# A change to a kernel

A Trainium2 kernel in raw Bass. Each change is traced through the code before it is run; then its result is given, and at the end why.

## The inputs

From the reference program:

~~~python
D_MODEL = 1024
BATCH = 1
SEQ = 256
DEPTH = 1
DEC_BATCH = 8
DEC_SEQ = 8
PAST_LEN = 256
PAGE_SIZE = 128
MLSTM_HEADS = 4
MLSTM_HEAD_DIM = D_MODEL // MLSTM_HEADS
MLSTM_WIDTH = MLSTM_HEADS * MLSTM_HEAD_DIM
MLSTM_CHUNK = 128
FOX_HEADS = 8
FOX_HEAD_DIM = D_MODEL // FOX_HEADS
FOX_WIDTH = FOX_HEADS * FOX_HEAD_DIM
Q_BLOCK = 128
N_GROUPS = 4
EXPERTS_PER_GROUP = 8
N_EXPERTS = N_GROUPS * EXPERTS_PER_GROUP
TOP_K_IN_GROUP = 2
D_EXPERT = D_MODEL // 4
RMS_EPS = 1e-6
SPLIT_SIZES = (MLSTM_WIDTH, MLSTM_WIDTH, MLSTM_WIDTH, MLSTM_WIDTH, MLSTM_HEADS, MLSTM_HEADS,
               FOX_WIDTH, FOX_WIDTH, FOX_WIDTH, FOX_HEADS, D_MODEL, D_MODEL)
N_IN = sum(SPLIT_SIZES)
kernel_name = "hybrid_mlstm_fox_hmoe_step"
~~~

The reference program's inputs, by name, type and shape:

~~~text
x_prompt: float32 [1, 256, 1024]
x_sample: float32 [8, 8, 1024]
cache_k: float32 [1, 20, 128, 8, 128]
cache_v: float32 [1, 20, 128, 8, 128]
cache_lf: float32 [1, 20, 128, 8]
state_C: float32 [1, 8, 4, 256, 256]
state_n: float32 [1, 8, 4, 256]
state_m: float32 [1, 8, 4]
page_table: int32 [8, 2]
norm1_g: float32 [1, 1024]
w_in: float32 [1, 1024, 9232]
b_igate: float32 [1, 4]
b_fgate_mlstm: float32 [1, 4]
b_fgate_fox: float32 [1, 8]
mlstm_norm_g: float32 [1, 4, 256]
q_norm_g: float32 [1, 128]
k_norm_g: float32 [1, 128]
w_branch_mlstm: float32 [1, 1024, 1024]
w_branch_fox: float32 [1, 1024, 1024]
w_out: float32 [1, 1024, 1024]
norm2_g: float32 [1, 1024]
w_router_group: float32 [1, 1024, 4]
b_router_group: float32 [1, 4]
w_router_expert: float32 [1, 1024, 32]
b_router_expert: float32 [1, 32]
w_gate: float32 [1, 32, 1024, 256]
w_up: float32 [1, 32, 1024, 256]
w_down: float32 [1, 32, 256, 1024]
~~~

## The kernel

This version passes the check below. Parts that the changes do not touch are left out, as marked.

~~~python
from contextlib import ExitStack
import concourse.bass as bass
from concourse import mybir
ALU = mybir.AluOpType
ACT = mybir.ActivationFunctionType
AX_X = mybir.AxisListType.X
F32 = mybir.dt.float32
F32R = mybir.dt.float32r
I32 = mybir.dt.int32
U32 = mybir.dt.uint32
P = 128
D = 1024
KC = D // P
TP, BS, TS = 256, 8, 8
NS = BS * TS
# ... lines 16 to 18 left out
HM, DM = 4, 256
DE = DM + 1
# ... lines 21 to 37 left out
CAP = 64
# ... lines 39 to 45 left out
DIAG = TS * HF + TS
# ... lines 47 to 51 left out
    def after(section, chunk, unit, n=0):
# ... lines 53 to 100 left out
    def __call__(self, ins, event=None):
# ... lines 102 to 105 left out
def hybrid_step(nc, A, O):
    AT = stages()
    fill, count = {}, {b: 0 for b in range(8)}
    for c in range(NCH):
        for u in range(units_of(c)):
            for st in AT[c, u]:
                for b in banks_of(st):
                    fill[st, b] = count[b]
                    count[b] += 1
    ctx = ExitStack()
    with ctx:
        handles = {}
        def sem(name):
            if name not in handles:
                handles[name] = ctx.enter_context(nc.semaphore(name))
            return handles[name]
        FW, RW = 33360, 19456
        fm = ctx.enter_context(nc.sbuf_tensor("fm", [P, FW], F32))
# ... lines 124 to 131 left out
        bank = [ctx.enter_context(nc.psum_tensor(f"bank{b}", [P, 512], F32)) for b in range(8)]
# ... lines 133 to 142 left out
        ident, ones, before = take(128), take(128), take(128)
        base_masks = top[0]
        low = fm[:, base_masks:base_masks + CW]
        upto, last, maskT, mask, after = take(128), take(128), take(128), take(128), take(128)
        negs = take(256)
        upto8, maskT8, mask8, last8 = take(64), take(64), take(64), take(64)
        e8, blk8, first8, maskHT = take(64), take(8), take(8), take(8)
# ... lines 150 to 157 left out
        ew = cube(take(48), 3)
# ... lines 159 to 166 left out
        vx01 = take(2 * HM * DE).rearrange("p (t h e) -> p t h e", t=2, h=HM)
# ... lines 168 to 170 left out
        vx2 = cube(take(HM * DE), HM)
        base_x = top[0]
        Cx = take(HM * 2 * DE).rearrange("p (h c e) -> p h c e", h=HM, c=2)
        Cin = [cube(take(2 * DE), 2) for _ in range(3)]
        Cout = [cube(take(2 * DE), 2) for _ in range(2)] + \
            [cube(fm[:, base_gb + KC * NT + 2 * DE * i:base_gb + KC * NT + 2 * DE * (i + 1)], 2) for i in range(NCOUT - 2)]
        W = take(3 * HM * P).rearrange("p (t h s) -> p t h s", t=3, h=HM)
        base_num = top[0]
        num = cube(take(HM * DE), HM)
        qm = take(2 * BS * DIAG)
        SW = [take(128) for _ in range(2)]
        kw = [take(DM) for _ in range(2)]
        kwm = [take(DM) for _ in range(2)]
        inter = take(DE)
# ... lines 185 to 259 left out
        def kM(t, h):
            return kM01[:, t, DM * h:DM * (h + 1)] if t < 2 else kM2[0:NS, DM * h:DM * (h + 1)]
        def vx(t, h, w=DE):
            return vx01[:, t, h, 0:w] if t < 2 else vx2[0:NS, h, 0:w]
# ... lines 264 to 296 left out
        def _(sp):
# ... lines 298 to 309 left out
            for c in range(RAW1, NCH):
                sp.wait_ge(sem("split_done"), c - RAW1 + 1)
                sp.dma_start(raw[c % RAW1], A["w_dense"][c]).then_inc(sem(f"raw_in{c % RAW1}"), 16)
                for u in range(units_of(c - 2)):
                    for kind, h, b in AT[c - 2, u]:
                        if kind == "SB":
# ... lines 316 to 318 left out
                            sp.dma_start(Cin[n % 3], A["state_C"][b, h]).then_inc(sem(f"cin_in{n % 3}"), 16)
# ... lines 320 to 383 left out
        def _(pool):
            g = Steps(pool, sem("pool_step"))
            def tri(dst, n, value, fillv, pattern, cm, base=0, op=ALU.is_ge):
                g(nc.gpsimd.affine_select(out=dst, in_=dst, compare_op=op, fill=fillv, base=base,
# ... lines 388 to 421 left out
            const(blk8[0:q, :], 1.0)
            tri(blk8[0:q, :], 8, 0, 0.0, [[-TS, BS]], 1)
            tri(blk8[0:q, :], 8, 0, 0.0, [[TS, BS]], -1, TS - 1)
            const(first8[0:q, :], 1.0)
            tri(first8[0:q, :], 8, 0, 0.0, [[-TS, BS]], 1, 0, op=ALU.is_equal)
            g(nc.gpsimd.memset(vx01[:, :, :, DM:DE], 1.0))
            g(nc.gpsimd.memset(vx2[0:q, :, DM:DE], 1.0))
            nc.gpsimd.memset(mprev[:, 0, :], 0.0).then_inc(sem("consts"), 1)
            def pe_past(st):
                b = banks_of(st)[-1]
                pool.wait_ge(sem(f"bank_full{b}"), fill[st, b] + 1)
# ... lines 433 to 487 left out
            def run_experts(base, total, table, rows):
                def packed(v, u, before=None):
# ... lines 490 to 496 left out
                    nc.gpsimd.tensor_tensor(small[0:1, 91:92], small[0:1, 93:94], small[0:1, 93:94], ALU.add)
                    nc.gpsimd.tensor_tensor(dst[:, :, CAP:2 * CAP], src, dst[:, :, 0:CAP], ALU.subtract)\
                        .then_inc(sem("e_packed"), 1)
                def step(i, u, v, left):
# ... lines 501 to 503 left out
                    pool.dma_start(rows[bass.ds((v - base) * CAP, CAP), :], yrow[64 * (u % 2):64 * (u % 2) + CAP, :])\
# ... lines 505 to 513 left out
            def gather(rows, places):
                for t in range(3):
                    for k in range(2):
                        idx = places[0:ROWS[t], 2 * t + k:2 * t + k + 1].bitcast(U32)
                        pool.indirect_dma_start(gat[2 * t + k][0:ROWS[t], :], None, rows,
# ... lines 519 to 533 left out
        def _(act):
            s = Steps(act, sem("act_step"))
            A_ = nc.scalar.activation
            def got(st, b):
                act.wait_ge(sem(f"bank_full{b}"), fill[st, b] + 1)
            def pe_past(st):
                b = banks_of(st)[-1]
                act.wait_ge(sem(f"bank_full{b}"), fill[st, b] + 1)
            def done(ins, b):
                s(ins, sem(f"bank_free{b}"))
            def split_hi(c):
# ... lines 545 to 547 left out
                s(A_(pair[c % 2][0], cube(raw[c % RAW1], KC), ACT.Copy), sem("hi_done"))
            def evac(c, u):
# ... lines 550 to 553 left out
                    for i in range(NCOUT):
                        act.wait_ge(sem(f"cout_out{i}"), 16 * (HM * BS // NCOUT))
                b = (n0 + u) % NRING
                if u == 2:
                    act.wait_ge(sem("unit_full"), n0 + u + 1)
                    if n_low(c):
                        act.wait_ge(sem("low_added"), n_low(c))
                    s(A_(low[0:NS, :], bank[b][NS:2 * NS, 0:CW], ACT.Copy), sem("low_taken"))
                    if sec != "out":
                        act.wait_ge(sem("low_added"), n_low(c) + 1)
                        s(A_(small[0:1, 95:96], small[0:1, 95:96], ACT.Copy), sem("unit_free_a"))
                    return
                if sec in ("bm", "bf", "out"):
                    return
                act.wait_ge(sem("unit_full"), n0 + u + 1)
                if sec in BY_FEATURE:
                    src, j = bank[b][:, 0:NT], 2 * cc + u
                    if sec == "mk":
                        ins = A_(kT[:, j, :], src, ACT.Copy, scale=DM ** -0.5)
                    elif sec == "mq":
                        ins = A_(qT[:, j, :], src, ACT.Copy)
                    else:
                        ins = A_({"mo": sgm, "ga": sga, "gb": sgb}[sec][:, j, :], src, ACT.Sigmoid)
                else:
                    r = ROWS[u]
                    src = bank[b][0:r, 0:CW]
                    if sec == "mv":
                        ins = A_(vx(u, cc, DM), src, ACT.Copy)
                    else:
                        ins = A_({"fk": fk, "fq": fq, "fv": fv}[sec][0:r, u, CW * cc:CW * (cc + 1)], src, ACT.Copy)
                s(ins, sem("unit_free_a"))
            for t in range(3):
                r = ROWS[t]
                act.wait_ge(sem(f"x_in{t}"), 16)
                s(A_(fm[0:r, base_gb:base_gb + D], xt[0:r, t, :], ACT.Square, accum_out=small[0:r, t:t + 1]), sem("x_squared"))
            act.wait_ge(sem("x_var"), 1)
            s(A_(small[:, 6:9], small[:, 3:6], ACT.Sqrt), sem("x_rooted"))
            split_hi(0)
            for n in range(6):
                t, half = n // 2, n % 2
                act.wait_ge(sem("xT_full"), n + 1)
                r = ROWS[t]
                s(A_(r1[0][:, 4 * half:4 * half + 4, TILE0[t]:TILE0[t] + r],
                     cube(bank[3 + n % 2][:, :], 4)[:, :, 0:r], ACT.Copy), sem("xT_hi"))
            split_hi(1)
            s(A_(samp[:, :, 0:NS], r1[0][:, :, TP:NT], ACT.Copy), sem("samp_hi"))
            def gate_exps():
                act.wait_ge(sem("gate_abs"), 1)
                s(A_(lf, cum, ACT.Exp, scale=-1.0))
# ... lines 603 to 608 stand in the diff
                    s(A_(ew, ew, ACT.Exp), sem("gate_exp"))
                    for t in range(3):
                        r = ROWS[t]
                        for h in range(HM):
                            ins = A_(W[0:r, t, h, 0:r], W[0:r, t, h, 0:r], ACT.Exp, bias=aa[0:r, t, h:h + 1])
                            if (t, h) == (2, HM - 1):
                                s(ins, sem("gate_W"))
            def KT(st):
                t = st[1]
                for i, b in enumerate((6, 7)):
                    got(st, b)
                    dst = kM01[:, t, 512 * i:512 * (i + 1)] if t < 2 else kM2[0:NS, 512 * i:512 * (i + 1)]
                    done(A_(dst, bank[b][0:ROWS[t], 0:512], ACT.Copy), b)
            def P1(st):
                _, c, h = st
                n = c * HM + h
                if n == 0:
                    act.wait_ge(sem("gate_exp"), 1)
                if n >= 2:
                    pe_past(("P2", (n - 2) // HM, (n - 2) % HM))
                s(A_(kw[n % 2], kM(c, h), ACT.Copy, scale=ew[:, c, 8 + h:9 + h]), sem("kw_ready"))
            def take_inter(st, c, h, n):
                got(st, 5)
                r = ROWS[c]
                if n >= 1:
                    act.wait_ge(sem("inter_used"), n)
                ins = A_(inter[0:r, :], bank[5][0:r, 0:DE], ACT.Copy, scale=ew[0:r, c, h:h + 1])
                done(ins, 5)
            def P2(st):
                _, c, h = st
                if c == 1:
                    take_inter(st, c, h, h)
            def F1(st):
                t = st[1]
                r = ROWS[t]
                act.wait_ge(sem("num_full"), HM * (t + 1))
                for h in range(HM):
                    s(A_(hv[0:r, 0:DM], num[0:r, h, 0:DM], ACT.Square, accum_out=small[0:r, 20 + h:21 + h]))
                s(A_(small[0:r, 24:28], small[0:r, 20:24], ACT.Copy), sem("num_squared"))
                act.wait_ge(sem("num_var"), t + 1)
                s(A_(small[0:r, 36:40], small[0:r, 32:36], ACT.Sqrt), sem("num_rooted"))
            def F2(st):
                t = st[1]
                r = ROWS[t]
                for i, b in enumerate((6, 7)):
                    act.wait_ge(sem("hv_full"), 2 * t + i + 1)
                    s(A_(r2[0][:, 4 * i:4 * i + 4, TILE0[t]:TILE0[t] + r], cube(hv, 4)[:, :, 0:r], ACT.Copy),
                      sem("ha_hi"))
            def SA(st):
# ... lines 658 to 672 stand in the diff
                src = (fk, fq)[w]
                n = 3 * w + t
                if n >= 1:
                    act.wait_ge(sem("sq_summed"), n)
                s(A_(sqt[0:r, :], src[0:r, t, :], ACT.Square), sem("squared"))
                act.wait_ge(sem("qk_var"), n + 1)
                s(A_(small[0:r, 60:68], small[0:r, 52:60], ACT.Sqrt), sem("qk_rooted"))
            def N2(st):
                _, w, t = st
                r = ROWS[t]
                for i, b in enumerate((6, 7)):
                    got(st, b)
                    ins = A_((fkT, fqT)[w][:, 4 * i:4 * i + 4, TILE0[t]:TILE0[t] + r],
                             cube(bank[b][:, :], 4)[:, :, 0:r], ACT.Copy)
                    done(ins, b)
                    s(A_(small[0:1, 95:96], small[0:1, 95:96], ACT.Copy), sem("t_copied"))
            def FP1(st):
                h = st[1]
                act.wait_ge(sem("fp_max"), h + 1)
                if h >= 1:
                    pe_past(("FP2", h - 1, 0))
                s(A_(Pp[:, 0:128], sS[:, 0:128], ACT.Exp, bias=small[:, 42:43], accum_out=small[:, 44:45]))
                s(A_(Pp[:, 128:384], sS[:, 128:384], ACT.Exp, bias=small[:, 43:44], accum_out=small[:, 45:46]),
                  sem("fp_exp"))
            def FP2(st):
                h = st[1]
                got(st, 5)
                if h >= 1:
                    pe_past(("FP3", h - 1, 0))
                ins = A_(PT, bank[5][:, 0:384], ACT.Copy)
                done(ins, 5)
                s(A_(small[0:1, 95:96], small[0:1, 95:96], ACT.Copy), sem("fp_pt"))
            def FS1(st):
                b = st[1]
                act.wait_ge(sem("fs_max"), b + 1)
                if b >= 1:
                    pe_past(("FS2", b - 1, 0))
                q = NS
                s(A_(Ps[0:q, 0:PAST], bank[3][0:q, 0:PAST], ACT.Exp, bias=small[0:q, 71:72],
                     accum_out=small[0:q, 72:73]))
                done(A_(Ps[0:q, PAST + TS * b:PAST + TS * (b + 1)], bank[3][0:q, PAST:KEYS], ACT.Exp,
                        bias=small[0:q, 71:72], accum_out=small[0:q, 73:74]), 3)
                s(A_(small[0:1, 95:96], small[0:1, 95:96], ACT.Copy), sem("fs_exp"))
            run = dict(G=G, KT=KT, P1=P1, P2=P2, F1=F1, F2=F2, SA=SA, SB=SB, N1=N1, N2=N2, FP1=FP1, FP2=FP2,
                       FS1=FS1)
            def take_turned(t):
                r = ROWS[t]
                for n in (2 * t, 2 * t + 1):
                    act.wait_ge(sem("h2T_full"), n + 1)
                    s(A_(h2T[:, 4 * (n % 2):4 * (n % 2) + 4, TILE0[t]:TILE0[t] + r],
                         cube(bank[3 + n % 2][:, :], 4)[:, :, 0:r], ACT.Copy), sem("h2T_taken"))
            for c in range(NCH):
                for u in range(units_of(c)):
# ... lines 726 to 735 left out
                    if (c, u) == LAST_ATT:
                        act.wait_ge(sem("o_full"), HF + BS)
                        for k in range(KC):
                            s(A_(r1[0][:, k, :], oT[:, k, :], ACT.Copy), sem("o_hi"))
# ... lines 740 to 748 left out
                if SECTIONS[c // CPS] == "bf":
                    cc = c % CPS
                    for j in (2 * cc, 2 * cc + 1):
                        act.wait_ge(sem("merged"), j + 1)
                        s(A_(r2[0][:, j, :], sga[:, j, :], ACT.Copy), sem("m_hi"))
                        s(A_(samp[:, j, 0:NS], sga[:, j, TP:NT], ACT.Copy), sem("samp_hi"))
            def expert_hi(n, m):
# ... lines 756 to 759 left out
                A_(e_half[m % NSPLIT][0], rawm[m % RAWM], ACT.Copy).then_inc(sem("e_hi"), 1)
# ... lines 761 to 764 left out
            for t in range(3):
                r = ROWS[t]
                s(A_(h2s[0][0:r, t, :], h2[0:r, t, :], ACT.Copy, scale=small[0:r, 9 + t:10 + t]), sem("h2_hi"))
# ... lines 768 to 774 left out
            for n in range(0, 2 * KC, 2):
                k, half = n // 2, n % 2
                act.wait_ge(sem("sorted_full"), n + 1)
                s(A_(xs[:, k, NT * half:NT * (half + 1)], bank[n % 4][:, 0:NT], ACT.Copy), sem("sorted_free_a"))
            def run_experts(base, total):
                def hi(v, u, j, to_come=EB):
                    expert_hi(*nth_unit(v, u, j, to_come))
                def take_y(v, u, before, to_come=EB):
# ... lines 783 to 785 left out
                    rows = slice(64 * (u % 2), 64 * (u % 2) + CAP)
                    for j in range(2):
                        ins = A_(yrow[rows, 512 * j:512 * (j + 1)], bank[4 + 2 * (u % 2) + j][0:CAP, :], ACT.Copy)
                    ins.then_inc(sem("e_y_taken"), 1)
                def step(i, u, v, left):
                    act.wait_ge(sem("e_used"), nth_unit(v, u, 1)[0] + 1)
                    A_(tmp[0:CAP, :], bank[u % 2][CAP:2 * CAP, :], ACT.Copy).then_inc(sem("e_low_taken"), 1)
# ... lines 793 to 801 left out
                    A_(htp[:, :, 0:CAP], cube(bank[2][:, 0:2 * CAP], 2), ACT.Copy).then_inc(sem("e_hT_hi"), 1)
# ... lines 803 to 812 left out
            A_(pack[0][:, :, 0:CAP], xs[:, :, 0:CAP], ACT.Copy).then_inc(sem("e_pack_hi"), 1)
# ... lines 814 to 817 left out
        def _(dve):
            s = Steps(dve, sem("dve_step"))
            v = nc.vector
            TT, TSC, STT, CP = v.tensor_tensor, v.tensor_scalar, v.scalar_tensor_tensor, v.tensor_copy
            def got(st, b):
                dve.wait_ge(sem(f"bank_full{b}"), fill[st, b] + 1)
            def pe_past(st):
                b = banks_of(st)[-1]
                dve.wait_ge(sem(f"bank_full{b}"), fill[st, b] + 1)
            def done(ins, b):
                s(ins, sem(f"bank_free{b}"))
# ... lines 829 to 832 left out
            s(TSC(small[:, 3:5], small[:, 0:2], 1.0 / D, EPS, ALU.mult, ALU.add))
            s(v.memset(small[:, 5:6], 1.0))
            s(TSC(small[0:NS, 5:6], small[0:NS, 2:3], 1.0 / D, EPS, ALU.mult, ALU.add), sem("x_var"))
# ... lines 836 to 838 left out
            for t in range(3):
                r = ROWS[t]
                s(STT(xt[0:r, t, :], xt[0:r, t, :], small[0:r, 9 + t:10 + t], g1row[0:r, :], ALU.mult, ALU.mult),
                  sem("xn"))
            for n in range(6):
# ... lines 844 to 846 left out
                w = (slice(None), slice(4 * half, 4 * half + 4), slice(TILE0[t], TILE0[t] + r))
# ... lines 848 to 858 left out
            s(TT(gin[:, 0:2, :], cube(bank[7][:, NT:NT + 32], 2), bias16.unsqueeze(1).broadcast_to([P, 2, 16]), ALU.add))
            s(TT(gin[0:NS, 2, :], bank[7][0:NS, NT + 32:NT + 48], bias16[0:NS, :], ALU.add))
# ... lines 861 to 875 left out
            def gate_tops(t, r):
                s(TT(mtop[0:r, t, 0:HM], amax[0:r, t, :], mprev[0:r, t, :], ALU.max))
                s(TT(mtop[0:r, t, HM:8], mtop[0:r, t, 0:HM], cum[0:r, t, 0:HM], ALU.add))
# ... lines 879 to 882 left out
            def G(st):
                n = st[1]
                if n == 1:
                    got(st, 3)
                    s(CP(cum[:, 0:2, :], cube(bank[3][:, 0:24], 2)))
                    done(CP(cum[0:NS, 2, :], bank[3][0:NS, 24:36]), 3)
# ... lines 889 to 892 left out
                if n == 2:
                    for t, b in enumerate((4, 5, 6)):
                        r = ROWS[t]
                        got(st, b)
                        p = bank[b][0:r, 0:HM * r].rearrange("p (h s) -> p h s", h=HM)
                        m = (mask if t < 2 else mask8)[0:r, 0:r].unsqueeze(1).broadcast_to([r, HM, r])
                        s(TT(p, p, m, ALU.add))
                        done(v.tensor_reduce(amax[0:r, t, :], p, AX_X, ALU.max), b)
                    gate_tops(0, P)
                    s(v.memset(small[:, 14:16], 0.0), sem("gate_top0"))
                if n == 3:
                    got(st, 3)
                    s(CP(mprev[:, 1, :], bank[3][:, HM:8]))
                    done(CP(lastv[:, 0, :], bank[3][:, 0:8]), 3)
                    got(st, 7)
                    done(CP(mprev[0:NS, 2, :], bank[7][0:NS, 0:HM]), 7)
# ... lines 909 to 913 left out
                if n == 4:
                    got(st, 3)
                    done(CP(lastv[:, 1, :], bank[3][:, 0:8]), 3)
                    got(st, 7)
                    done(CP(lastv[0:NS, 2, :], bank[7][0:NS, 0:8]), 7)
                    s(v.memset(small[:, 14:16], 0.0), sem("m_last"))
                    s(v.memset(ew[NS:P, 2, :], 0.0))
                    for t in range(3):
                        r = ROWS[t]
                        s(TT(ew[0:r, t, 0:4], mprev[0:r, t, :], mtop[0:r, t, 0:HM], ALU.subtract))
                        s(TSC(ew[0:r, t, 4:8], mtop[0:r, t, HM:8], -1.0, None, ALU.mult))
                        s(TT(ew[0:r, t, 8:12], aa[0:r, t, :], lastv[0:r, t, 0:HM], ALU.subtract))
                        s(TT(ew[0:r, t, 12:16], mprev[0:r, t, :], lastv[0:r, t, 0:HM], ALU.subtract))
                    for t, b in enumerate((4, 5, 6)):
                        r = ROWS[t]
                        got(st, b)
                        p = bank[b][0:r, 0:HM * r].rearrange("p (h s) -> p h s", h=HM)
                        m = (maskT if t < 2 else maskT8)[0:r, 0:r].unsqueeze(1).broadcast_to([r, HM, r])
                        done(TT(W[0:r, t, :, 0:r], p, m, ALU.add), b)
                    s(v.memset(small[:, 14:16], 0.0), sem("gate_args"))
                    dve.wait_ge(sem("gate_exp"), 1)
                    s(TT(small[0:NS, 52:84].rearrange("p (b h) -> p b h", b=BS),
                         first8[0:NS, :].unsqueeze(2).broadcast_to([NS, BS, HM]),
                         ew[0:NS, 2, 12:16].unsqueeze(1).broadcast_to([NS, BS, HM]), ALU.mult), sem("decay_rows"))
                if n == 5:
                    got(st, 3)
                    done(CP(dec8, bank[3][:, 0:32]), 3)
            def P1(st):
                _, c, h = st
                n = c * HM + h
                got(st, 3)
# ... lines 945 to 948 left out
                done(TT(SW[n % 2], bank[3][:, 0:128], W[:, c, h, :], ALU.mult), 3)
            def P2(st):
                _, c, h = st
                got(st, 4)
                if c == 0:
                    done(CP(num[:, h, :], bank[4][:, 0:DE]), 4)
                    s(v.memset(small[0:1, 94:95], 0.0), sem("num_full"))
                else:
                    dve.wait_ge(sem("bank_free5"), fill[st, 5] + 1)
                    done(TT(num[:, h, :], bank[4][:, 0:DE], inter, ALU.add), 4)
                    s(v.memset(small[0:1, 94:95], 0.0), sem("num_full"))
                    s(v.memset(small[0:1, 94:95], 0.0), sem("inter_used"))
                for k, b in enumerate((6, 7)):
                    got(st, b)
                    if c == 0:
                        done(CP(Cx[:, h, k, :], bank[b][:, 0:DE]), b)
                    else:
                        done(STT(Cx[:, h, k, :], Cx[:, h, k, :], ew[:, 1, 12 + h:13 + h], bank[b][:, 0:DE],
                                 ALU.mult, ALU.add), b)
                s(v.memset(small[0:1, 94:95], 0.0), sem("cx_first" if c == 0 else "cx_done"))
            def F1(st):
                t = st[1]
                r = ROWS[t]
                dve.wait_ge(sem("num_squared"), t + 1)
                d = num[0:r, :, DM]
                s(TSC(small[0:r, 28:32], d, -1.0, None, ALU.mult))
                s(TT(small[0:r, 28:32], small[0:r, 28:32], d, ALU.max))
                s(TT(small[0:r, 28:32], small[0:r, 28:32], ew[0:r, t, 4:8], ALU.max))
                s(v.reciprocal(small[0:r, 40:44], small[0:r, 28:32]))
                s(TT(small[0:r, 32:36], small[0:r, 40:44], small[0:r, 40:44], ALU.mult))
                s(TT(small[0:r, 32:36], small[0:r, 32:36], small[0:r, 24:28], ALU.mult))
                s(TSC(small[0:r, 32:36], small[0:r, 32:36], 1.0 / DM, EPS, ALU.mult, ALU.add), sem("num_var"))
                dve.wait_ge(sem("num_rooted"), t + 1)
                s(v.reciprocal(small[0:r, 44:48], small[0:r, 36:40]))
                s(TT(small[0:r, 44:48], small[0:r, 44:48], small[0:r, 40:44], ALU.mult))
                for h in range(HM):
                    s(TSC(num[0:r, h, 0:DM], num[0:r, h, 0:DM], small[0:r, 44 + h:45 + h], None, ALU.mult),
                      sem("num_normed"))
            def F2(st):
                t = st[1]
                r = ROWS[t]
                for i, b in enumerate((6, 7)):
                    got(st, b)
                    w = (slice(None), slice(4 * i, 4 * i + 4), slice(TILE0[t], TILE0[t] + r))
                    done(TT(cube(hv, 4)[:, :, 0:r], cube(bank[b][:, :], 4)[:, :, 0:r], sgm[w], ALU.mult), b)
                    s(v.memset(small[0:1, 94:95], 0.0), sem("hv_full"))
                    dve.wait_ge(sem("ha_hi"), 2 * t + i + 1)
                    s(TT(r2[1][w], cube(hv, 4)[:, :, 0:r], r2[0][w], ALU.subtract), sem("ha_split"))
            def SA(st):
                h = st[1]
                got(st, 3)
                n = 2 * HM + h
                pe_past(("P2", 1, HM - 2 + h) if h < 2 else ("SB", h - 2, BS - 1))
                done(TT(SW[n % 2][0:NS, 0:64], bank[3][0:NS, 0:64], W[0:NS, 2, h, 0:64], ALU.mult), 3)
                if h == 0:
                    s(v.memset(qm, 0.0))
                else:
                    pe_past(("SB", h - 1, BS - 1))
                for k in range(2):
                    s(CP(diag(qm[:, 576 * k:576 * (k + 1)]), qT[:, 2 * h + k, TP:NT].rearrange("p (b t) -> p b t", t=TS)),
                      sem("qm_full"))
            def SB(st):
                _, h, b = st
                n = h * BS + b
                if n >= NCOUT:
                    dve.wait_ge(sem(f"cout_out{n % NCOUT}"), 16 * (n // NCOUT))
                for k, bk in enumerate((6, 7)):
                    got(st, bk)
                    done(STT(Cout[n % NCOUT][:, k, :], Cin[n % 3][:, k, :], dec8[:, HM * b + h:HM * b + h + 1],
                             bank[bk][:, 0:DE], ALU.mult, ALU.add), bk)
# ... lines 1019 to 1027 stand in the diff
                _, w, t = st
                r = ROWS[t]
                src = (fk, fq)[w]
                n = 3 * w + t
                dve.wait_ge(sem("squared"), n + 1)
                s(v.tensor_reduce(small[0:r, 52:60], cube(sqt[0:r, :], HF), AX_X, ALU.add), sem("sq_summed"))
                s(TSC(small[0:r, 52:60], small[0:r, 52:60], 1.0 / DF, EPS, ALU.mult, ALU.add), sem("qk_var"))
                dve.wait_ge(sem("qk_rooted"), n + 1)
                s(v.reciprocal(small[0:r, 68:76], small[0:r, 60:68]))
                x3 = cube(src[0:r, t, :], HF)
                s(TT(x3, x3, small[0:r, 68:76].unsqueeze(2).broadcast_to([r, HF, DF]), ALU.mult))
                if n == 0:
                    dve.wait_ge(sem("qk_gain_in"), 32)
                    s(TSC(gq, gq, DF ** -0.5, None, ALU.mult))
                g = (gk, gq)[w][0:r, :].unsqueeze(1).broadcast_to([r, HF, DF])
                s(TT(x3, x3, g, ALU.mult), sem("k_normed" if w == 0 else "q_normed"))
            def FP1(st):
                h = st[1]
                got(st, 7)
                if h >= 1:
                    dve.wait_ge(sem("fp_exp"), h)
                done(TT(sS[:, 0:128], bank[7][:, 0:128], mask, ALU.add), 7)
                got(st, 4)
                s(CP(sS[:, 128:256], bank[4][:, 0:128]))
                done(TT(sS[:, 256:384], bank[4][:, 128:256], mask, ALU.add), 4)
                s(v.tensor_reduce(small[:, 40:41], sS[:, 0:128], AX_X, ALU.max))
                s(v.tensor_reduce(small[:, 41:42], sS[:, 128:384], AX_X, ALU.max))
                s(TSC(small[:, 42:44], small[:, 40:42], -1.0, None, ALU.mult), sem("fp_max"))
                dve.wait_ge(sem("fp_exp"), h + 1)
                s(v.reciprocal(small[:, 46:48], small[:, 44:46]))
                s(TSC(Pp[:, 0:128], Pp[:, 0:128], small[:, 46:47], None, ALU.mult))
                s(TSC(Pp[:, 128:384], Pp[:, 128:384], small[:, 47:48], None, ALU.mult), sem("fp_prob"))
            def FP3(st):
                h = st[1]
                got(st, 6)
                done(CP(oT[:, h, 0:TP], bank[6][:, 0:TP]), 6)
                s(v.memset(small[0:1, 94:95], 0.0), sem("o_full"))
            def FS0(st):
                b = st[1]
                if b == 0:
                    dve.wait_ge(sem("att_zeroed"), 1)
                else:
                    pe_past(("FS1", b - 1, 0))
                new = slice(TP + TS * b, TP + TS * (b + 1))
                s(CP(KTc[:, :, PAST:KEYS], fkT[:, :, new]))
                s(CP(diag(qms), fqT[:, :, new]))
                dve.wait_ge(sem("keys_in"), 16 * 2 * NPAGES * (b + 1))
                w = slice(2 * (b % 2), 2 * (b % 2) + 2)
                s(CP(lfe[:, w, :].rearrange("p j (h t) -> p j h t", t=TS),
                     lfp[:, w, :].unsqueeze(3).broadcast_to([P, 2, HF, TS])), sem("fs_ready"))
            def FS1(st):
                b = st[1]
                q = NS
                got(st, 3)
                s(TT(bank[3][0:q, PAST:KEYS], bank[3][0:q, PAST:KEYS], maskHT[0:q, :], ALU.add))
# ... lines 1083 to 1089 left out
                s(TT(small[0:q, 74:75], small[0:q, 72:73], small[0:q, 73:74], ALU.add))
                s(v.reciprocal(small[0:q, 75:76], small[0:q, 74:75]))
                s(TSC(Ps[0:q, :], Ps[0:q, :], small[0:q, 75:76], None, ALU.mult), sem("fs_prob"))
            def FS2(st):
                b = st[1]
                got(st, 5)
# ... lines 1096 to 1099 left out
                done(CP(diag(PTm[0:NS, 2, :]), bank[5][0:NS, 128:192].rearrange("p (h t) -> p h t", t=TS)), 5)
                s(v.memset(small[0:1, 94:95], 0.0), sem("fs_pt"))
            def FS3(st):
                b = st[1]
                got(st, 4)
                if b >= 1:
                    dve.wait_ge(sem("bank_full6"), fill[("FS4", b - 1, 0), 6] + 1)
                done(CP(Ob[0:NS, :], bank[4][0:NS, 0:DF]), 4)
                s(v.memset(small[0:1, 94:95], 0.0), sem("fs_o"))
            def FS4(st):
                b = st[1]
                got(st, 6)
                done(CP(oT[:, :, TP + TS * b:TP + TS * (b + 1)],
# ... lines 1113 to 1116 left out
            def evac(c, u):
# ... lines 1118 to 1124 left out
                if u == 2 and sec != "out":
                    dve.wait_ge(sem("low_taken"), n_low(c) + 1)
                    dst = vx(u, cc, DM) if sec == "mv" else \
                        {"fk": fk, "fq": fq, "fv": fv}[sec][0:NS, u, CW * cc:CW * (cc + 1)]
                    s(TT(dst, bank[b][0:NS, 0:CW], low[0:NS, :], ALU.add), sem("low_added"))
# ... lines 1130 to 1134 left out
                elif sec == "bf":
                    s(TT(sgb[:, j, :], bank[b][:, 0:NT], sgb[:, j, :], ALU.mult), sem("unit_free_v"))
                    s(TT(sga[:, j, :], sga[:, j, :], sgb[:, j, :], ALU.add), sem("merged"))
                else:
# ... lines 1139 to 1143 left out
                    w = slice(CW * cc, CW * (cc + 1))
                    if u == 2:
                        dve.wait_ge(sem("low_taken"), n_low(c) + 1)
                        s(TT(xr[0:r, u, w], low[0:r, :], xr[0:r, u, w], ALU.add), sem("low_added"))
                    s(TT(x1[0:r, u, w], bank[b][0:r, 0:CW], xr[0:r, u, w], ALU.add),
# ... lines 1149 to 1173 left out
            s(TSC(small[:, 3:5], small[:, 0:2], 1.0 / D, EPS, ALU.mult, ALU.add))
            s(v.memset(small[:, 5:6], 1.0))
            s(TSC(small[0:NS, 5:6], small[0:NS, 2:3], 1.0 / D, EPS, ALU.mult, ALU.add), sem("x_var"))
# ... lines 1177 to 1180 left out
            def h2_low(t):
                r = ROWS[t]
                dve.wait_ge(sem("h2_hi"), t + 1)
                s(STT(h2s[1][0:r, t, :], h2[0:r, t, :], small[0:r, 9 + t:10 + t], h2s[0][0:r, t, :], ALU.mult, ALU.subtract),
                  sem("h2_split"))
            dve.wait_ge(sem("router_full"), 1)
            for t in range(3):
                r = ROWS[t]
                s(STT(lg[0:r, t, :], bank[5][0:r, 36 * t:36 * (t + 1)], small[0:r, 9 + t:10 + t], rb36[0:r, :],
                      ALU.mult, ALU.add))
# ... lines 1191 to 1200 left out
            for t in range(3):
# ... lines 1202 to 1204 left out
                s(v.tensor_reduce(el8[:, t, :], esel[:, t, :].rearrange("p (g e) -> p e g", g=NG), AX_X, ALU.add))
# ... lines 1206 to 1209 left out
            for k in range(2):
                s(STT(picks[:, :, k], gidx[:, :, 0], float(EPG), eidx[:, :, k], ALU.mult, ALU.add))
                s(TT(hot[k], iota[:, 0:NE].unsqueeze(1).broadcast_to([P, 3, NE]),
                     picks[:, :, k:k + 1].broadcast_to([P, 3, NE]), ALU.is_equal))
            s(TT(chosen, hot[0], hot[1], ALU.add), sem("chosen"))
# ... lines 1215 to 1224 left out
            for k in range(2):
                s(TT(esel, hot[k], rank, ALU.mult))
                s(v.tensor_reduce(scal[3 * k], esel, AX_X, ALU.add))
                s(TT(esel, hot[k], offs.unsqueeze(1).broadcast_to([P, 3, NE]), ALU.mult))
                s(v.tensor_reduce(scal[3 * k + 1], esel, AX_X, ALU.add))
                s(TT(place[:, :, k], scal[3 * k], scal[3 * k + 1], ALU.add))
            for t in range(3):
                r = ROWS[t]
                s(TSC(onehot[0:r, t, :], iota[0:r, :], place[0:r, t, 0:1], None, ALU.is_equal))
                s(STT(onehot[0:r, t, :], iota[0:r, :], place[0:r, t, 1:2], onehot[0:r, t, :], ALU.is_equal, ALU.add),
# ... lines 1235 to 1239 left out
            s(v.tensor_reduce(wsum, gexp, AX_X, ALU.add))
            s(TSC(wden, second, 1.0, None, ALU.add))
# ... lines 1242 to 1245 left out
            for k in range(2):
                s(STT(slot3[:, :, k], picks[:, :, k], float(CAP), scal[3 * k], ALU.mult, ALU.add))
                s(STT(crowd3[:, :, k], picks[:, :, k], float(JB * CAP), scal[3 * k], ALU.mult, ALU.add))
            s(CP(flag_i, most[0:1, 0:1]))
            s(CP(off_i, offs[0:1, :]))
            for j in range(JB):
                s(TSC(blkf[0:1, :, j], offs[0:1, :], float(CAP * j), float(SLOTS), ALU.add, ALU.min))
# ... lines 1253 to 1270 left out
            def run_experts(base, total):
                def lo(v, u, j, to_come=EB):
                    expert_lo(*nth_unit(v, u, j, to_come))
                def step(i, u, v, left):
                    dve.wait_ge(sem("e_low_taken"), v + 1)
                    TT(gu[0:CAP, :], bank[u % 2][0:CAP, :], tmp[0:CAP, :], ALU.add).then_inc(sem("e_gu"), 1)
# ... lines 1277 to 1300 left out
            for t in range(3):
                r = ROWS[t]
                dve.wait_ge(sem(f"gathered{t}"), 32)
                for k in range(2):
                    s(STT(xe[0:r, t, :], gat[2 * t + k][0:r, :], wts[0:r, t, k:k + 1], xe[0:r, t, :], ALU.mult, ALU.add),
                      sem("y_done") if k else None)
        @block.tensor
        def _(pe):
            mm = nc.tensor.matmul
            n_act = units(SECTIONS.index("bm") * CPS)[0]
            def claim(st, b):
                if fill[st, b]:
                    pe.wait_ge(sem(f"bank_free{b}"), fill[st, b])
            def full(ins, b):
                ins.then_inc(sem(f"bank_full{b}"), 1)
# ... lines 1316 to 1382 left out
            def G(st):
                n = st[1]
                if n == 1:
                    pe.wait_ge(sem("gates_out"), 1)
                    for t in range(3):
                        r = ROWS[t]
                        ins = mm(bank[3][0:r, 12 * t:12 * t + 12], (upto if t < 2 else upto8)[0:r, 0:r], lf[0:r, t, :],
                                 start=True, stop=True, skip_group_check=True)
                    full(ins, 3)
                if n == 2:
                    pe.wait_ge(sem("gate_diag"), 1)
                    for t, b in enumerate((4, 5, 6)):
                        r = ROWS[t]
                        full(mm(bank[b][0:r, 0:HM * r], ones[0:r, 0:r], dg[0:r, t, 0:HM * r], start=True, stop=True), b)
                if n == 3:
                    pe.wait_ge(sem("gate_top0"), 1)
                    claim(st, 3)
                    full(mm(bank[3][:, 0:8], last, mtop[:, 0, :], start=True, stop=True), 3)
                    claim(st, 7)
                    full(mm(bank[7][0:NS, 0:HM], e8[0:BS, :], small[0:BS, 90:94], start=True, stop=True), 7)
                if n == 4:
                    pe.wait_ge(sem("gate_tops"), 1)
                    claim(st, 3)
                    full(mm(bank[3][:, 0:8], last, mtop[:, 1, :], start=True, stop=True), 3)
                    claim(st, 7)
                    full(mm(bank[7][0:NS, 0:8], last8[0:NS, :], mtop[0:NS, 2, :], start=True, stop=True), 7)
                    for t, b in enumerate((4, 5, 6)):
                        r = ROWS[t]
                        claim(st, b)
                        full(mm(bank[b][0:r, 0:HM * r], ones[0:r, 0:r], dg[0:r, t, 0:HM * r], start=True, stop=True), b)
                if n == 5:
                    pe.wait_ge(sem("decay_rows"), 1)
                    claim(st, 3)
                    full(mm(bank[3][:, 0:32], ones[0:NS, :], small[0:NS, 52:84], start=True, stop=True), 3)
            def KT(st):
# ... lines 1418 to 1421 left out
                for i, b in enumerate((6, 7)):
# ... lines 1423 to 1425 left out
                                                  kT[:, 4 * i + j, TILE0[t]:TILE0[t] + r], ident)
                    full(ins, b)
            def scores(b, c, h):
                r, w = ROWS[c], slice(TILE0[c], TILE0[c] + ROWS[c])
                for k in range(2):
                    ins = mm(bank[b][0:r, 0:r], kT[:, 2 * h + k, w], qT[:, 2 * h + k, w], start=(k == 0), stop=(k == 1))
                full(ins, b)
            def P1(st):
                _, c, h = st
                claim(st, 3)
                scores(3, c, h)
            def P2(st):
                _, c, h = st
                n = c * HM + h
                if c == 1:
                    pe.wait_ge(sem("cx_first"), h + 1)
                    claim(st, 5)
                    for k in range(2):
                        ins = mm(bank[5][:, 0:DE], qT[:, 2 * h + k, P:2 * P], Cx[:, h, k, :], start=(k == 0), stop=(k == 1))
                    full(ins, 5)
                pe.wait_ge(sem("bank_free3"), fill[("P1", c, h), 3] + 1)
                claim(st, 4)
                if c == 0:
                    pe.wait_ge(sem("unit_free_a"), units(first("mv") + h + 1)[0])
                full(mm(bank[4][:, 0:DE], SW[n % 2], vx(c, h), start=True, stop=True), 4)
                pe.wait_ge(sem("kw_ready"), n + 1)
                for k, b in enumerate((6, 7)):
                    claim(st, b)
                    full(mm(bank[b][:, 0:DE], kw[n % 2][:, P * k:P * (k + 1)], vx(c, h), start=True, stop=True), b)
            def F2(st):
                t = st[1]
                r = ROWS[t]
                for i, b in enumerate((6, 7)):
                    claim(st, b)
                    for j in range(4):
                        k = 4 * i + j
                        if j % 2 == 0:
                            pe.wait_ge(sem("num_normed"), HM * t + k // 2 + 1)
                        ins = nc.tensor.transpose(bank[b][:, P * j:P * j + r],
                                                  num[0:r, k // 2, P * (k % 2):P * (k % 2 + 1)], ident[0:r, 0:r])
                    full(ins, b)
            def SA(st):
                _, h, _ = st
                claim(st, 3)
                scores(3, 2, h)
            def SB(st):
                _, h, b = st
                n = h * BS + b
                if b == 0:
                    claim(("SB", h, BS - 1), 5)
# ... lines 1476 to 1483 stand in the diff
                    claim(st, 4)
                    full(mm(bank[4][0:NS, 0:DE], SW[(2 * HM + h) % 2][0:NS, 0:64], vx(2, h), start=True, stop=True), 4)
# ... lines 1486 to 1493 stand in the diff
                pe.wait_ge(sem(("k_normed", "q_normed")[w]), t + 1)
                for i, b in enumerate((6, 7)):
                    claim(st, b)
                    for j in range(4):
                        ins = nc.tensor.transpose(bank[b][:, P * j:P * j + r],
                                                  (fk, fq)[w][0:r, t, P * (4 * i + j):P * (4 * i + j + 1)],
                                                  ident[0:r, 0:r])
                    full(ins, b)
            def FP1(st):
                h = st[1]
                col = [lf[:, t, HM + h:HM + h + 1].broadcast_to([P, P]) for t in range(2)]
                claim(st, 7)
                mm(bank[7][:, 0:P], fqT[:, h, 0:P], fkT[:, h, 0:P], start=True, stop=False)
                full(mm(bank[7][:, 0:P], col[0], negs[:, 0:P], start=False, stop=True), 7)
                claim(st, 4)
                mm(bank[4][:, 0:TP], fqT[:, h, P:TP], fkT[:, h, 0:TP], start=True, stop=False)
                mm(bank[4][:, 0:TP], col[0], negs, start=False, stop=False)
                full(mm(bank[4][:, P:TP], col[1], negs[:, 0:P], start=False, stop=True), 4)
            def FP2(st):
                h = st[1]
                pe.wait_ge(sem("fp_prob"), h + 1)
                claim(st, 5)
                for j in range(3):
                    ins = nc.tensor.transpose(bank[5][:, P * j:P * (j + 1)], Pp[:, P * j:P * (j + 1)], ident)
                full(ins, 5)
            def FP3(st):
                h = st[1]
                pe.wait_ge(sem("fp_pt"), h + 1)
                claim(st, 6)
                mm(bank[6][:, 0:TP], fv[:, 0, DF * h:DF * (h + 1)], PT[:, 0:TP], start=True, stop=False)
                full(mm(bank[6][:, P:TP], fv[:, 1, DF * h:DF * (h + 1)], PT[:, TP:TP + P], start=False, stop=True), 6)
            def FS1(st):
                b = st[1]
                q = NS
                pe.wait_ge(sem("fs_ready"), b + 1)
                pe.wait_ge(sem("keys_in"), 16 * 2 * NPAGES * (b + 1))
                claim(st, 3)
                for h in range(HF):
                    mm(bank[3][0:q, 0:KEYS], qms[:, 64 * h:64 * (h + 1)], KTc[:, h, :], start=(h == 0), stop=False)
                l0, l1 = lfe[:, 2 * (b % 2), :], lfe[:, 2 * (b % 2) + 1, :]
                mm(bank[3][0:q, 0:P], l0, after, start=False, stop=False)
                mm(bank[3][0:q, 0:P], l1, ones, start=False, stop=False)
                mm(bank[3][0:q, P:2 * P], l1, after, start=False, stop=False)
                full(mm(bank[3][0:q, PAST:KEYS], lfn[0:q, :], upto8[0:q, TS * b:TS * (b + 1)],
                        start=False, stop=True), 3)
            def FS2(st):
                b = st[1]
                pe.wait_ge(sem("fs_prob"), b + 1)
                claim(st, 5)
                for j, w in enumerate((P, P, NS)):
                    ins = nc.tensor.transpose(bank[5][0:w, 64 * j:64 * (j + 1)], Ps[0:NS, P * j:P * j + w],
                                              ident[0:NS, 0:NS])
                full(ins, 5)
            def FS3(st):
# ... lines 1548 to 1559 left out
                full(ins, 4)
            def FS4(st):
# ... lines 1562 to 1564 left out
                full(nc.tensor.transpose(bank[6][:, 0:64], Ob[0:NS, :], ident[0:NS, 0:NS]), 6)
# ... lines 1566 to 1578 left out
            def logits(t):
                r = ROWS[t]
                pe.wait_ge(sem("h2T_taken"), 2 * t + 2)
                for k in range(KC):
                    ins = mm(bank[5][0:r, 36 * t:36 * (t + 1)], h2T[:, k, TILE0[t]:TILE0[t] + r], wr3[:, k, :],
                             start=(k == 0), stop=(k == KC - 1), skip_group_check=True)
# ... lines 1585 to 1606 left out
            for t in range(3):
                r = ROWS[t]
                for e in range(t):
                    mm(bank[6][0:r, NE * t:NE * (t + 1)], ones[:, 0:r], chosen[:, e, :], start=(e == 0), stop=False,
                       skip_group_check=True)
                mm(bank[6][0:r, NE * t:NE * (t + 1)], before[0:r, 0:r], chosen[0:r, t, :], start=(t == 0), stop=True,
                   skip_group_check=True)
            for t in range(3):
                r = ROWS[t]
                mm(bank[6][:, 128:160], ones[0:r, :], chosen[0:r, t, :], start=(t == 0), stop=(t == 2),
                   skip_group_check=True)
            pe.wait_ge(sem("chosen"), 2)
            mm(bank[6][:, 96:96 + NE], cnts[0:NE, 0:1].broadcast_to([NE, P]), before[0:NE, 0:NE], start=True, stop=True,
               skip_group_check=True).then_inc(sem("router_full"), 1)
# ... lines 1621 to 1634 left out
            def run_experts(base, total):
                def gate_up(v, u, j, between=None):
# ... lines 1637 to 1643 left out
                    for k in range(KC):
                        for i in range(2):
                            ins = mm(bank[u % 2][:, FE * j:FE * (j + 1)], pack[u % 2][:, k, :], w[i][:, k, :],
                                     start=(k == 0 and i == 0), stop=(k == KC - 1 and i == 1), skip_group_check=True)
# ... lines 1648 to 1681 left out
def kernel(**inputs):
# ... lines 1683 to 1698 left out
    arrays = {
# ... lines 1700 to 1706 left out
        "state_C": np.ascontiguousarray(state.reshape(BS, HM, 2, P, DE).transpose(0, 1, 3, 2, 4)),
# ... lines 1708 to 1715 left out
    outs = {
        "y_prompt": (P, 2, D), "y_sample": (NS, D), "k_prompt": (P, 2, D), "v_prompt": (P, 2, D),
        "lf_prompt": (P, 2, HF), "k_sample": (NS, D), "v_sample": (NS, D), "lf_sample": (NS, HF),
        "C_prompt": (P, HM, 2, DE), "m_prompt": (1, HM), "C_sample": (BS, HM, P, 2, DE), "m_sample": (BS, HM),
# ... lines 1720 to 1727 left out
    def rows(a, *shape):
        return np.ascontiguousarray(a.transpose(1, 0, 2)).reshape(shape)
    Cp = np.ascontiguousarray(o["C_prompt"].transpose(1, 2, 0, 3)).reshape(1, 1, HM, DM, DE)
    Cs = np.ascontiguousarray(o["C_sample"].transpose(0, 1, 3, 2, 4)).reshape(1, BS, HM, DM, DE)
    return (rows(o["y_prompt"], 1, TP, D), o["y_sample"].reshape(BS, TS, D),
            rows(o["k_prompt"], 1, 1, TP, HF, DF), rows(o["v_prompt"], 1, 1, TP, HF, DF),
            rows(o["lf_prompt"], 1, 1, TP, HF),
# ... lines 1735 to 1738 left out
~~~

## The check

Each version is built for the chip and then run in the instruction-level simulator with its race detector on. The run must end, and the outputs must be finite and agree with the reference within bounds. A version can fail by a data race, a semaphore race, a deadlock, NaN or inf, wrong values, a read of memory that it has not written, or a refusal by the build. The simulator fills memory that was never written with NaN and refuses most reads of bytes that still belong to an earlier tile.

## Change 1, to the kernel above

~~~diff
--- before.py
+++ after.py
@@ -603,6 +603,7 @@
                 s(A_(lf, lf, ACT.Ln, bias=1.0), sem("gate_ln"))
             gate_exps()
             act.wait_ge(sem("consts"), 1)
+            s(A_(blk8[NS:2 * NS, :], blk8[0:NS, :], ACT.Copy))
             def G(st):
                 if st[1] == 4:
                     act.wait_ge(sem("gate_args"), 1)
@@ -658,15 +659,20 @@
                 h = st[1]
                 n = 2 * HM + h
                 pe_past(("P2", 1, HM - 2 + h) if h < 2 else ("SB", h - 2, BS - 1))
-                s(A_(kw[n % 2][0:NS, :], kM(2, h), ACT.Copy, scale=ew[0:NS, 2, 8 + h:9 + h]), sem("kw_ready"))
+                s(A_(vx2[NS:2 * NS, h, :], vx2[0:NS, h, :], ACT.Copy))
+                for k in range(2):
+                    s(A_(kw[n % 2][NS * k:NS * (k + 1), 0:P], kM(2, h)[:, P * k:P * (k + 1)], ACT.Copy,
+                         scale=ew[0:NS, 2, 8 + h:9 + h]), sem("kw_ready") if k else None)
             def SB(st):
                 _, h, b = st
                 n = h * BS + b
                 if n >= 2:
                     pe_past(("SB", (n - 2) // BS, (n - 2) % BS))
-                s(A_(kwm[n % 2][0:NS, :], kw[h % 2][0:NS, :], ACT.Copy, scale=blk8[0:NS, b:b + 1]), sem("kwm_ready"))
+                s(A_(kwm[n % 2][:, 0:P], kw[h % 2][:, 0:P], ACT.Copy, scale=blk8[:, b:b + 1]), sem("kwm_ready"))
                 if b == BS - 1:
-                    take_inter(st, 2, h, HM + h)
+                    got(st, 5)
+                    act.wait_ge(sem("inter_used"), HM + h)
+                    s(A_(inter[0:NS, :], bank[5][NS:2 * NS, 0:DE], ACT.Copy), sem("inter_upper"))
             def N1(st):
                 _, w, t = st
                 r = ROWS[t]
@@ -1019,9 +1025,12 @@
                 s(v.memset(small[0:1, 94:95], 0.0), sem("cout_full"))
                 s(v.memset(small[0:1, 94:95], 0.0), sem("cin_used"))
                 if b == BS - 1:
+                    dve.wait_ge(sem("inter_upper"), h + 1)
+                    TT(inter[0:NS, :], bank[5][0:NS, 0:DE], inter[0:NS, :], ALU.add).then_inc(sem("bank_free5"), 1)
+                    dve.wait_ge(sem("bank_free5"), fill[st, 5] + 1)
                     got(st, 4)
-                    dve.wait_ge(sem("bank_free5"), fill[st, 5] + 1)
-                    done(TT(num[0:NS, h, :], bank[4][0:NS, 0:DE], inter[0:NS, :], ALU.add), 4)
+                    done(STT(num[0:NS, h, :], inter[0:NS, :], ew[0:NS, 2, h:h + 1], bank[4][0:NS, 0:DE],
+                             ALU.mult, ALU.add), 4)
                     s(v.memset(small[0:1, 94:95], 0.0), sem("num_full"))
                     s(v.memset(small[0:1, 94:95], 0.0), sem("inter_used"))
             def N1(st):
@@ -1476,8 +1485,8 @@
                     pe.wait_ge(sem("qm_full"), 2 * (h + 1))
                 pe.wait_ge(sem(f"cin_in{n % 3}"), 16 * (n // 3 + 1))
                 for k in range(2):
-                    ins = mm(bank[5][0:NS, 0:DE], qm[:, 576 * k + 64 * b:576 * k + 64 * (b + 1)], Cin[n % 3][:, k, :],
-                             start=(b == 0 and k == 0), stop=(b == BS - 1 and k == 1))
+                    ins = mm(bank[5][NS * k:NS * (k + 1), 0:DE], qm[:, 576 * k + 64 * b:576 * k + 64 * (b + 1)],
+                             Cin[n % 3][:, k, :], start=(b == 0), stop=(b == BS - 1), skip_group_check=True)
                 if b == BS - 1:
                     full(ins, 5)
                     pe.wait_ge(sem("bank_free3"), fill[("SA", h, 0), 3] + 1)
@@ -1486,8 +1495,8 @@
                 pe.wait_ge(sem("kwm_ready"), n + 1)
                 for k, bk in enumerate((6, 7)):
                     claim(st, bk)
-                    ins = mm(bank[bk][:, 0:DE], kwm[n % 2][0:NS, P * k:P * (k + 1)], vx(2, h), start=True, stop=True)
-                    full(ins, bk)
+                    rows = slice(NS * k, NS * (k + 1))
+                    full(mm(bank[bk][:, 0:DE], kwm[n % 2][rows, 0:P], vx2[rows, h, :], start=True, stop=True), bk)
             def N2(st):
                 _, w, t = st
                 r = ROWS[t]
~~~

### Trace

1. The hunks in order.
- ACT prologue: after the `consts` wait, a copy of `blk8[0:NS]` into `blk8[NS:2 * NS]`.
- ACT SA: `vx2[0:64, h]` is copied to partitions 64-127. `kw` becomes [128, 128], with feature half k on partitions 64k to 64k+63. `kw_ready` rises on the second copy only.
- ACT SB: `kwm` uses 128 partitions and 128 columns. At b = 7, `take_inter` is replaced by a copy of bank 5's upper half to `inter`, which raises the new `inter_upper`.
- DVE SB at b = 7: waits `inter_upper`, adds bank 5's lower half into `inter` and raises `bank_free5`. Then a `STT` with `ew` and bank 4 writes `num`.
- PE SB: half k of the state product goes to bank 5, partitions 64k to 64k+63, with `skip_group_check`.
- PE SB: the update product for half k uses rows 64k to 64k+63 of `kwm` and `vx2`, into banks 6 and 7.

2. Are the new `blk8` rows defined before use? `blk8` is `take(8)` of `fm`, a [P, FW] tensor, so partitions 64-127 exist. The pool fills rows 0-63 through `g(...)`, and `consts` rises on the later `mprev` memset. The overlapping fills of `blk8` are all the pool's own, so their order among themselves rests on what `Steps` does; its body is left out. The same `consts` wait stands directly before the new copy. SB's `scale=blk8[:, b:b + 1]` comes later on ACT, behind an `s(...)` step. The copied rows hold the same 0/1 block mask, so row 64+q has the mask of row q, as the second half requires.

3. Is `vx2[0:NS, h, :]` complete when ACT reads it in SA? Column 256 comes from the pool before `consts`. Columns 0-255 come from DVE, `TT(dst, bank[b][0:NS, 0:CW], low[0:NS, :], ALU.add)`, raising `low_added`. ACT's evac of the same unit waits `low_added` at `n_low(c) + 1` before raising `unit_free_a`.

Could SA(0) precede that evac in ACT's program? SA(0) waits for P2(1, 2) on PE. The chunk-0 P2 stages supply the `cx_first` counts that chunk 1 waits for; each of them waits `unit_free_a` through the mv chunk of its head, and P2(1, 2) itself needs `cx_first` >= 3. For heads 0 to 2 an evac after SA(0) would already block ACT for ever; SA(1) waits for P2(1, 3), which covers head 3. SA(2) and SA(3) follow. Every head's value is therefore in place and seen by ACT.

4. Reuse of `kw`. SA(0) has n = 8 and slot 0; its wait is P2(1, 2), n = 6, the last PE reader of slot 0. SA(1) takes slot 1 after P2(1, 3), n = 7. SA(2) and SA(3) wait SB(h-2, 7), and the only readers of those slots since are ACT's own kwm instructions. For k = 0 the copy takes features 0-127 to rows 0-63; for k = 1 it takes 128-255 to rows 64-127. Both scale by `ew[0:NS, 2, 8 + h:9 + h]`, on the input's partitions. All 128 rows of columns 0-127 are written before SB reads `kw[h % 2][:, 0:P]`. The count of `kw_ready` stays one per SA. Passing `None` matches DVE's `sem("y_done") if k else None`.

ACT reading partitions 0-63 and writing 64-127 is the mirror of the evac copy `low[0:NS]` from `bank[b][NS:2 * NS]`. Both starts are quadrant starts and 64 partitions fit.

5. `kwm` and the update product. At n = 0 and 1 there is no wait; earlier use of the slots is not printed. At n = 17 (h = 2, b = 1), ACT waits for SB(1, 7), n = 15, the last PE reader of slot 1. At n = 31 it waits n = 29. `banks_of(st)[-1]` has its body left out; the DVE and PE loops end on bank 7.

For k = 0, rows 0-63 give features 0-127 into bank 6; for k = 1, rows 64-127 give features 128-255 into bank 7. Both operands start on the same partition, 0 or 64, so row tiles agree. The Trainium skill's PSUM page warns that different row tiles must not write one PSUM bank at once; here the two go to different banks. The next writes of 6 and 7 are held by `claim`. Matmuls complete in program order by the TensorE page, so bank 7's signal also covers the first read of `kwm`.

6. Do the two accumulations in bank 5 destroy each other? k = 0 writes partitions 0-63, quadrants 0-1; k = 1 writes 64-127, quadrants 2-3. Both start at b = 0. The Trainium skill on PSUM says a first matmul clears flags only in the quadrants written, and groups in different quadrants are independent. M is 64, one column tile at 0 or 64, and 257 fp32 columns take 1028 of 2048 bytes. At b = 1 to 6 both add; at b = 7 both stop, and `full(ins, 5)` sits on the last matmul. `skip_group_check` is already used on matmuls sharing a bank. The result is the old sum split into its two feature halves.

7. Bank 5's evacuation. ACT passes `got(st, 5)`, reads partitions 64-127 and raises `inter_upper` to h+1. DVE waits for h+1 and only then reads partitions 0-63. No two engines read the bank together, and DVE inherits PE's completion through ACT. PE's next claim needs the increment on DVE's `TT`, which follows both reads.

Does `bank_free5` admit a mixed count? With fill f, PE reaches this product only after f frees. The one new increment is the DVE `TT`, giving f+1; the removed `done(ins, 5)` was its only predecessor for this fill. DVE's own wait for f+1 therefore waits for that `TT` to land, so the following `STT` reads a finished `inter`, although the `TT` bypasses `s`.

8. `inter` reuse. ACT waits `inter_used` >= 4+h. Chunk 1's P2 gives 4, and each earlier SB head one more. At h = 0 the value 4 follows P2(1, 3); at h = 3 the value 7 follows SB(2, 7). The final memset raising `inter_used` comes after the `STT` passed through `done`, as before.

9. Legality and arithmetic. `TT` takes one PSUM input, bank 5, and one SBUF input; `STT` takes `inter` and a scalar from SBUF and bank 4 from PSUM. Each has one PSUM tensor. All start at partition 0. The result is bank4 + (lower + upper)·`ew[.., h]`, and the old code scaled the sum first by the same factor. DVE waited `gate_exp` in G 4, so `ew` is ready.

10. Deadlock at b = 7? PE fills 5 without needing ACT's new copy, goes on to 4, then waits for `kwm_ready`. ACT emits that kwm before `got(st, 5)`. DVE drains 6 and 7, then waits `inter_upper`. ACT's `inter_used` wait needs only the previous head. No cycle closes.

11. Weighing. The riskiest new access is the pair of half-bank accumulations with two readers in bank 5; `dve.wait_ge(sem("inter_upper"), h + 1)` and the increment on the `TT` close it. The left-out lines could hide an alias of the upper rows of `vx2` or `blk8`, though both come from `take` over all partitions. No printed line yields a fault; the forecast is a pass.

Verdict before the run: it passes the check (chance of passing: 84 in 100).

### Result

The version passed the check. It also gave the right result on a Trainium2 chip.

## Why change 1 passed

A near version failed with a data race:

~~~text
RaceCondition: Single-core race (core 0)
READ(fm) without proper synchronization with prior op WRITE(fm) which is DVE instruction #239, but this READ is only synchronized with DVE instructions through #238.
Prior Instruction I-4605 : DVE TensorTensor wait:S[inter_upper]>=1 out=[dt.float32@fm_set+32242:[[33360, 64], [1, 257]]] in=[dt.float32@bank5_set:[[512, 64], [1, 257]], dt.float32@fm_set+32242:[[33360, 64], [1, 257]]] op=AluOpType.add  update:S[bank_free5]++1
[cut]
~~~

From that version to this one:

~~~diff
--- before.py
+++ after.py
@@ -1027,5 +1027,6 @@
                 if b == BS - 1:
                     dve.wait_ge(sem("inter_upper"), h + 1)
-                    done(TT(inter[0:NS, :], bank[5][0:NS, 0:DE], inter[0:NS, :], ALU.add), 5)
+                    TT(inter[0:NS, :], bank[5][0:NS, 0:DE], inter[0:NS, :], ALU.add).then_inc(sem("bank_free5"), 1)
+                    dve.wait_ge(sem("bank_free5"), fill[st, 5] + 1)
                     got(st, 4)
                     done(STT(num[0:NS, h, :], inter[0:NS, :], ew[0:NS, 2, h:h + 1], bank[4][0:NS, 0:DE],
~~~

The easiest place to break was `inter` on DVE. The new `TT` writes `inter[0:NS, :]` and the `STT` reads it as its first tensor, both on the same engine, with only `got(st, 4)`, a wait on PE, between them otherwise.

In the near version that `TT` went through `done(..., 5)`, which does raise `bank_free5`, but no printed DVE line waited for that increment. The run stopped with a READ of `fm` "only synchronized with DVE instructions through #238" while the write is DVE instruction #239, I-4605: the `TensorTensor` that waits `inter_upper` >= 1 and writes `fm_set+32242`, 64 rows of 257. The printed part does not name the reader; the `STT` is the one printed instruction that reads `inter` after that `TT`, and the repair's wait, with which the run passed, stands between the two.

The passing version lets the `TT` raise `bank_free5` directly and adds `dve.wait_ge(sem("bank_free5"), fill[st, 5] + 1)`. PE reaches this product only after `fill[st, 5]` frees, so that value is met only by this `TT`'s completion.

The rule is in the Trainium skill's VectorE page: the DRAIN does not make a same-engine read-after-write safe; a semaphore does. The message agrees.

Bank 5 itself holds because the two halves lie in different quadrants, and DVE reads its half only after `inter_upper`.

The trace in hindsight. The forecast was right. Step 7 decided it: it names the wait on f+1, which the near version lacked. Its remark that the `TT` bypasses `s` is not what matters: in the near version the `TT` went through `s`, by way of `done`, and the race was still there. Step 11 ranked the two bank 5 readers as riskiest and did not give the wait on f+1 among its closing lines, though step 7 had.

Step 2 rested on the left-out body of `Steps` for the pool's order, step 5 on the unprinted earlier use of `kwm` and body of `banks_of`, and step 11 left aliasing of upper rows open. The pass settles these for the simulator, and the correct chip run shows no harm there.

Rechecked: slots n = 8 against 6, n = 17 against 15, 257 × 4 = 1028 bytes, `inter_used` 4 + h.

To carry over. When a fused accumulation is split so that one VectorE instruction writes a buffer that a following one reads, check that between them VectorE has a wait from which the writer's completion follows, or an explicit drain; an increment that only another engine waits for does not by itself order the pair.
